# A change to a kernel

A Trainium2 kernel in raw Bass. Each change is traced through the code before it is run; then its result is given, and at the end why.

## The inputs

From the reference program:

~~~python
D_MODEL = 1024
BATCH = 1
SEQ = 256
DEPTH = 2
N_MEM = 256
EPS = 1e-6
ATTN_HEADS = 8
ATTN_KV_HEADS = 2
ATTN_REP = ATTN_HEADS // ATTN_KV_HEADS
ATTN_HEAD_DIM = 64
ATTN_WIDTH = ATTN_HEADS * ATTN_HEAD_DIM
ATTN_KV_WIDTH = ATTN_KV_HEADS * ATTN_HEAD_DIM
WINDOW = 128
ATTN_BLOCK = 128
S5_WIDTH = 512
S5_GROUP = 16
S5_GROUPS = S5_WIDTH // S5_GROUP
S5_STATE = 64
S5_DT_MIN = 0.001
S5_DT_MAX = 0.1
SSD_INNER = D_MODEL
SSD_HEAD_DIM = 64
SSD_HEADS = SSD_INNER // SSD_HEAD_DIM
SSD_GROUPS = 2
SSD_STATE = 64
SSD_CONV = 4
SSD_CHUNK = 128
SSD_CONV_DIM = SSD_INNER + 2 * SSD_GROUPS * SSD_STATE
N_BRANCH = 3
IN_COLS = ATTN_WIDTH + 2 * ATTN_KV_WIDTH + S5_WIDTH + SSD_INNER + SSD_CONV_DIM + SSD_HEADS + N_BRANCH * D_MODEL
XA_HEADS = 4
XA_HEAD_DIM = 64
XA_WIDTH = XA_HEADS * XA_HEAD_DIM
PEER_HEADS = 8
PEER_KEY_DIM = 256
PEER_N_KEYS = 128
PEER_N_EXPERTS = PEER_N_KEYS * PEER_N_KEYS
PEER_TOPK = 16
PEER_TOKEN_BLOCK = 128
~~~

The reference program's inputs, by name, type and shape:

~~~text
x: float32 [1, 256, 1024]
mem: float32 [1, 256, 1024]
norm_mix: float32 [2, 1024]
w_in: float32 [2, 1024, 6672]
attn_sinks: float32 [2, 8]
s5_lambda_re: float32 [2, 32, 64]
s5_lambda_im: float32 [2, 32, 64]
s5_log_dt: float32 [2, 32]
s5_b_re: float32 [2, 32, 64, 16]
s5_b_im: float32 [2, 32, 64, 16]
s5_c_re: float32 [2, 32, 16, 64]
s5_c_im: float32 [2, 32, 16, 64]
s5_d: float32 [2, 512]
s5_glu_a: float32 [2, 512, 1024]
s5_glu_b: float32 [2, 512, 1024]
ssd_conv_w: float32 [2, 4, 1280]
ssd_conv_b: float32 [2, 1280]
ssd_dt_bias: float32 [2, 16]
ssd_a_log: float32 [2, 16]
ssd_d: float32 [2, 16]
ssd_norm: float32 [2, 1024]
w_attn_out: float32 [2, 512, 1024]
w_ssd_out: float32 [2, 1024, 1024]
w_o: float32 [2, 1024, 1024]
norm_xattn: float32 [2, 1024]
norm_mem: float32 [2, 1024]
xa_wq: float32 [2, 1024, 256]
xa_wkv: float32 [2, 1024, 512]
xa_wo: float32 [2, 256, 1024]
norm_ffn: float32 [2, 1024]
peer_wq: float32 [2, 1024, 2048]
peer_k1: float32 [2, 128, 128]
peer_k2: float32 [2, 128, 128]
peer_u: float32 [2, 16384, 1024]
peer_v: float32 [2, 16384, 1024]
norm_final: float32 [1024]
~~~

## The kernel

This version passes the check below. Parts that the changes do not touch are left out, as marked.

~~~python
from contextlib import ExitStack
import math
import numpy as np
import concourse.bass as bass
from concourse import mybir
from concourse.alu_op_type import AluOpType as ALU
F32, F32R, U32, I32 = mybir.dt.float32, mybir.dt.float32r, mybir.dt.uint32, mybir.dt.int32
ACT = mybir.ActivationFunctionType
AX = mybir.AxisListType
P = 128
D = 1024
SEQ = 256
TT = SEQ // P
KT = D // P
HALF = 512
EPS = 1e-6
HEADS, KVH, REP, HD = 8, 2, 4, 64
# ... lines 18 to 20 left out
PH, TOPK, NKEYS = 8, 16, 128
EXPERTS = NKEYS * NKEYS
MAGIC = 12582912.0
TWO_PI = 6.283185
FAR = 1e30
UNIT = 1024
RING = 4
U_QKVUX, U_XK, U_XV, U_Z, U_GAB, U_ATTN, U_GC, U_GLU, U_SSD, U_WO, U_XQ, U_XO = (
    0, 20, 22, 24, 32, 48, 52, 60, 68, 76, 84, 86)
UNITS = 88
J_QKVUX, J_XK, J_XV, J_Z, J_GAB, J_ATTN, J_GC, J_GLU, J_SSD, J_WO, J_XQ, J_XO = (
    0, 10, 11, 12, 16, 24, 28, 32, 40, 44, 48, 49)
JOBS = 53
UNITS_OF_JOB = ([2 * n + 2 for n in range(10)] + [22, 24] + [28, 28, 32, 32] + [34 + 2 * n for n in range(8)]
                + [49, 50, 51, 52] + [54, 56, 58, 60] + [61 + n for n in range(8)] + [70, 72, 74, 76]
                + [80, 80, 84, 84] + [86] + [87, 87, 88, 88])
# ... lines 37 to 43 left out
NPAR = _at
# ... lines 45 to 49 left out
NCONST = _at
SLOTS = 8
ROW = 2 * D
class Signal:
    def __init__(self, sem, per, pre=0):
        self.sem, self.per, self.pre = sem, per, pre
    def at(self, layer, k):
        return layer * self.per + (k + self.pre)
def build(nc, depth, x_d, mem_d, units_d, wq_d, par_d, const_d, gffn_d, gfin_d, table_d, memT_d, out_d):
    ctx = ExitStack()
    with ctx:
        def sb(name, shape, dt=F32):
            return ctx.enter_context(nc.sbuf_tensor(name, shape, dt))
        def sig(name, per, pre=0):
            return Signal(ctx.enter_context(nc.semaphore(name)), per, pre)
        const = sb("const", [P, NCONST])
        par = sb("par", [P, NPAR])
# ... lines 67 to 71 left out
        b_hi, b_lo = sb("b_hi", [P, KT, SEQ], F32R), sb("b_lo", [P, KT, SEQ], F32R)
        wdt_hi, wdt_lo = sb("wdt_hi", [P, P], F32R), sb("wdt_lo", [P, P], F32R)
        arena = sb("arena", [P, SLOTS * ROW])
        gates = sb("gates", [P, 16 * SEQ])
        zs = sb("zs", [P, TT, D])
        uT = sb("uT", [P, 4, SEQ])
        gnat = uT[:, :, :].rearrange("p a b -> p (a b)")
        kvx = sb("kvx", [P, 2 * HALF])
        small = sb("small", [P, 800])
        def cst(name):
            return const[:, CCOLS[name][0]:CCOLS[name][1]]
        def pr(name):
            return par[:, COLS[name][0]:COLS[name][1]]
        def cut(t, start, *shape):
            n = int(np.prod(shape))
            v = t[:, start:start + n]
            if len(shape) == 2:
                v = v.rearrange("p (a b) -> p a b", b=shape[1])
            if len(shape) == 3:
                v = v.rearrange("p (a b c) -> p a b c", b=shape[1], c=shape[2])
            return v
        ident, later, upto = cst("ident"), cst("later"), cst("upto")
        sc0, sc1 = cut(gates, 0, HEADS, P), cut(gates, 1024, HEADS, 2 * P)
        pT0 = cut(gates, 3072, HEADS * P)
        pT1 = cut(arena, 8992, TT, HEADS * P)
        gT = cut(gates, 0, 16, SEQ)
        qT, kT, vN = cut(arena, 4896, REP, SEQ), cut(arena, 5920, SEQ), cut(arena, 2048, TT, P)
        kxT, vx = cut(kvx, 0, 2, SEQ), cut(kvx, HALF, TT, SEQ)
        memT = cut(arena, 7968, KT, SEQ)
        Zr, Zi, Cr, Ci = (cut(arena, 512 * i, S5TILES, 32) for i in range(4))
        Zflat = [cut(arena, 512 * i, 4 * P) for i in range(2)]
        xbcT, xbcC = cut(arena, 2304, 10, SEQ + 3), cut(arena, 13824, 10, SEQ)
        bb = cut(arena, 15136, 3, 256)
        S5N = 4 * SEQ
        rot_r, rot_i, tmp1, tmp2 = (cut(arena, 4896 + i * S5N, 4, SEQ) for i in range(4))
        sn, cs = [cut(arena, 8992 + i * S5N, 4, SEQ) for i in (0, 2)], [cut(arena, 8992 + i * S5N, 4, SEQ) for i in (1, 3)]
        phi, turn = cut(arena, 13088, 4, SEQ), cut(arena, 14112, 4, SEQ)
        xflat = xn[:, :, :].rearrange("p a b -> p (a b)")
        xr_, xi_ = cut(xflat, 0, 4, SEQ), cut(xflat, S5N, 4, SEQ)
        xsn, xdt = cut(arena, 0, TT, D), cut(arena, 2048, TT, D)
        adU, decayE = cut(arena, 4096, SSDH, P), cut(arena, 6144, SSDH, P)
        xdec, bN, s0 = cut(arena, 8192, D), cut(arena, 9216, P), cut(arena, 9344, HALF)
        cbm, ytmp = cut(arena, 9856, 4, P), cut(arena, 10368, D)
        sgate = cut(arena, 8192, 2, HALF)
        mergedT = cut(arena, 11392, KT, SEQ)
# ... lines 117 to 129 left out
        def tiny(*shape):
            n = int(np.prod(shape))
            _free[0] += n
            assert _free[0] <= 798
            return cut(small, _free[0] - n, *shape)
# ... lines 135 to 141 stand in the diff
        act_dot, act_gelu, act_w = tiny(16), tiny(16), tiny(16)
# ... lines 143 to 145 left out
        e_i = sb("e_i", [P, 16], I32)
# ... lines 147 to 157 left out
        psum = ctx.enter_context(nc.psum_tensor("psum", [P, 8, HALF], F32))
        PJ, M = [psum[:, i, :] for i in range(2)], [psum[:, i, :] for i in range(2, 8)]
        const_in = sig("const_in", 0, 0)
        x_in, mem_in = sig("x_in", 0), sig("mem_in", 0)
        par_in = sig("par_in", 16)
# ... lines 163 to 167 left out
        ms_ready, root_ready = sig("ms_ready", 4, 1), sig("root_ready", 4, 1)
        xn_ready = sig("xn_ready", 8, 2)
        xT_full, hT_ready = sig("xT_full", 16, 4), sig("hT_ready", 16, 4)
        hi_ready, lo_ready, unit_used = sig("hi_ready", UNITS), sig("lo_ready", UNITS), sig("unit_used", UNITS)
        proj_free = [sig("proj_free0", 27), sig("proj_free1", 26)]
        score_full, score_read = sig("score_full", 4), sig("score_read", 1)
        max_ready, exp_ready, p_ready = sig("max_ready", 2), sig("exp_ready", 2), sig("p_ready", 2)
# ... lines 175 to 182 stand in the diff
        bu_full, bu_read, state_ready, y_full = sig("bu_full", 4), sig("bu_read", 4), sig("state_ready", 4), sig("y_full", 4)
        ys5_pre, ys5_gelu, ys5_ready = sig("ys5_pre", 4), sig("ys5_gelu", 1), sig("ys5_ready", 1)
# ... lines 185 to 189 left out
        cb_full, cb_ready = sig("cb_full", 1), sig("cb_ready", 1)
# ... lines 191 to 197 stand in the diff
        hn_ready = sig("hn_ready", 1)
# ... lines 199 to 205 left out
        row_used = sig("row_used", PH * TT * TOPK)
        peer_added = sig("peer_added", PH * TT)
        gather_go = sig("gather_go", 0)
        routed = sig("routed", PH)
# ... lines 210 to 220 stand in the diff
            sp.dma_start(memT_d.rearrange("p (k t) -> p k t", k=KT), memT0).then_inc(memT_out.sem, 16)
            sp.wait_ge(memT_out.sem, 16)
            with sp.Fori(0, depth) as L:
                sp.wait_ge(hT_ready.sem, hT_ready.at(L, 4))
# ... lines 225 to 296 left out
        def _(pe):
# ... lines 298 to 337 left out
            with pe.Fori(0, depth) as L:
# ... lines 339 to 355 left out
                def columns_T(j, n, src):
                    out = job(j)
                    for i in range(2):
                        tile_T(out[:, i * SEQ:(i + 1) * SEQ], unit(n + i), 0, KT, src).then_inc(unit_used.sem, 1)
                def narrow_T(j, n, k0):
                    out, w = job(j), unit(n)
                    for i in range(2):
                        m = tile_T(out[:, i * SEQ:(i + 1) * SEQ], w, i, 4, bT, k0)
                    m.then_inc(unit_used.sem, 1)
# ... lines 365 to 401 left out
                def s5_inputs(c):
                    if c == 0:
                        pe.wait_ge(zT_ready.sem, zT_ready.at(L, 2))
                    else:
                        pe.wait_ge(bu_read.sem, bu_read.at(L, c))
                    for part in range(2):
                        for b in range(4):
                            r = slice(32 * b, 32 * b + 32)
                            m = nc.tensor.matmul(M[b][:, part * SEQ:(part + 1) * SEQ], Zflat[part][r, c * P:(c + 1) * P],
                                                 uT[r, c, :], start=True, stop=True)
                    m.then_inc(bu_full.sem, 1)
                def s5_outputs(c):
                    pe.wait_ge(state_ready.sem, state_ready.at(L, c + 1))
                    if c >= 2:
                        pe.wait_ge(ys5_pre.sem, ys5_pre.at(L, c - 1))
                    for part, (mat, val) in enumerate(((Cr, xr_), (Ci, xi_))):
                        for b in range(4):
                            m = nc.tensor.matmul(M[4 + c % 2][32 * b:32 * b + 32, 0:SEQ], mat[:, 4 * c + b, :],
# ... lines 420 to 432 stand in the diff
                        k = (kt % 4) * SEQ
                        m = product(out[:, tt * SEQ:(tt + 1) * SEQ], both(bT, ALLP, kt, slice(tt * P, (tt + 1) * P)),
# ... lines 435 to 448 stand in the diff
                        t = nc.tensor.transpose(M[2 + G][:, j * P:(j + 1) * P], sc0[:, 4 * G + j, :], ident)
                    t.then_inc(pT_full.sem, 1)
                pe.wait_ge(ys5_pre.sem, ys5_pre.at(L, 4))
# ... lines 452 to 538 left out
                for g in range(2):
                    m = nc.tensor.matmul(M[g][:, :], xbcC[64 * g:64 * g + 64, 9, P:SEQ], s0[64 * g:64 * g + 64, :],
# ... lines 541 to 549 stand in the diff
# ... lines 550 to 592 left out
        def _(act):
            A = nc.scalar.activation
# ... lines 595 to 601 stand in the diff
                A(hs, frac, ACT.Sin, scale=TWO_PI / 2)
                act.drain()
# ... lines 604 to 609 stand in the diff
                    for n in range(made[0], min(upto, UNITS)):
                        act.wait_ge(unit_in[n % RING].sem, unit_in[n % RING].at(L, 16 * (n // RING + 1)))
                        if n >= RING:
                            act.wait_ge(unit_used.sem, unit_used.at(L, n - RING + 1))
                        A(w_hi[:, n % RING, :], ring[:, n % RING, :], ACT.Copy).then_inc(hi_ready.sem, 1)
                        made[0] = n + 1
                def evac(j, out, func=ACT.Copy, **kw):
                    weights_hi(UNITS_OF_JOB[j] + 3)
                    act.wait_ge(unit_used.sem, unit_used.at(L, UNITS_OF_JOB[j]))
                    n = out.shape
                    src = PJ[j % 2][:, :] if len(n) == 2 else PJ[j % 2][:, :].rearrange("p (a b) -> p a b", a=n[1])
                    A(out, src, func, **kw).then_inc(proj_free[j % 2].sem, 1)
# ... lines 622 to 637 stand in the diff
                        A(phi[:, b, :], cst("time"), ACT.Copy, scale=th2pi[:, 4 * c + b:4 * c + b + 1])
                    act.drain()
                    A(turn, phi, ACT.Copy, bias=MAGIC).then_inc(phi_ready.sem, 1)
                def trig(c):
                    act.wait_ge(frac_ready.sem, frac_ready.at(L, c + 1))
# ... lines 643 to 655 stand in the diff
                    for h in range(HEADS):
# ... lines 657 to 685 stand in the diff
# ... lines 686 to 720 left out
                for n in range(4):
                    freed = proj_free[(J_ATTN + n) % 2]
                    act.wait_ge(freed.sem, freed.at(L, (J_ATTN + n) // 2 + 1))
                    evac(J_GC + n, gT[:, 2 * n:2 * n + 2, :], ACT.Sigmoid)
# ... lines 725 to 735 stand in the diff
                norm_root(ms_ready.at(L, 3), 1)
# ... lines 737 to 744 left out
                for tt in range(TT):
                    for kb in range(TT):
                        act.wait_ge(pTx_full.sem, pTx_full.at(L, 2 * tt + kb + 1))
# ... lines 748 to 754 stand in the diff
                def peer_out(h):
                    act.wait_ge(qh_full.sem, qh_full.at(L, h + 1))
                    A(qh, PJ[0][:, :].rearrange("p (a t) -> p a t", a=2), ACT.Copy).then_inc(qh_ready.sem, 1)
                    act.wait_ge(sk_full.sem, sk_full.at(L, h + 1))
                    A(sk, PJ[1][:, :].rearrange("p (r k) -> p r k", r=4), ACT.Copy).then_inc(sk_ready.sem, 1)
                def peer_exp(h, tt):
                    act.wait_ge(top_ready.sem, top_ready.at(L, h * TT + (tt + 1)))
# ... lines 762 to 768 stand in the diff
                        A(act_gelu[:, k:k + 1], act_dot[:, k:k + 1], ACT.Gelu_apprx_tanh)
                        act.drain()
                        A(act_w[:, k:k + 1], act_gelu[:, k:k + 1], ACT.Copy, scale=gcur[:, tt, k:k + 1])
                        act.drain()
                        if n >= 4:
                            act.wait_ge(row_used.sem, row_used.at(L, h * (TT * TOPK) + (n - 3)))
# ... lines 775 to 793 stand in the diff
        def _(dve):
            V = nc.vector
# ... lines 796 to 807 stand in the diff
                for tt in range(TT):
                    if gain is None:
                        TS(xn[:, tt, :], src[:, tt, :], rstd[:, tt:tt + 1], None, ALU.mult).then_inc(xn_ready.sem, 1)
# ... lines 811 to 822 stand in the diff
                        src = M[2 * tt + half][:, :].rearrange("p (i t) -> p i t", i=4)
                        if gain is None:
                            i = cut_in_two(h_hi[:, ks, ts], h_lo[:, ks, ts], src)
                        else:
                            TTn(h_hi[:, ks, ts], src, bc(gain[:, ks], 2, [P, 4, P]), ALU.mult)
                            dve.drain()
                            for k in range(4):
                                kt = 4 * half + k
# ... lines 831 to 838 stand in the diff
                for half in range(2):
                    dve.wait_ge(xT_full.sem, 2 * tt + half + 1)
# ... lines 841 to 843 left out
# ... lines 844 to 868 stand in the diff
                    V.max(topv[:, r, 0:8], sk[:, r, :])
# ... lines 870 to 920 left out
            def publish(L, h, tt):
# ... lines 922 to 925 left out
                V.tensor_copy(idx[:, tt, :], idx_next[:, tt, :]).then_inc(idx_ready.sem, 1)
                dve.drain()
# ... lines 928 to 936 stand in the diff
                        s = k % SLOTS
                        dve.wait_ge(row_in[s].sem, row_in[s].at(L, h * (16 * TT * TOPK // SLOTS) + 16 * (n // SLOTS + 1)))
# ... lines 939 to 947 left out
                        if more and k == 7:
# ... lines 949 to 954 stand in the diff
                        i = TTn(x[:, tt, c], x[:, tt, c], M[2 * tt + half][:, :], ALU.add)
# ... lines 956 to 958 left out
# ... lines 959 to 984 stand in the diff
                TS(nr, ar, -1.0, None, ALU.add)
# ... lines 986 to 1007 left out
# ... lines 1008 to 1013 stand in the diff
# ... lines 1014 to 1028 left out
                dve.drain()
# ... lines 1030 to 1052 stand in the diff
                        ys5_pre.sem, 1)
                for c in range(4):
# ... lines 1055 to 1057 left out
                    TTn(rot_r, br, C, ALU.mult)
# ... lines 1059 to 1066 stand in the diff
                    dve.drain()
                    for v in (rot_r, rot_i):
# ... lines 1069 to 1074 stand in the diff
                    TTn(xr_, rot_r, C, ALU.mult)
                    TTn(tmp1, rot_i, S, ALU.mult)
                    TTn(xi_, rot_r, S, ALU.mult)
                    TTn(tmp2, rot_i, C, ALU.mult)
# ... lines 1079 to 1086 stand in the diff
                dve.wait_ge(proj_free[0].sem, proj_free[0].at(L, 5))
                V.tensor_copy(eid[:, 1:2], layer_base)
                dve.drain()
                for k in range(4):
                    for c in range(10):
                        src = xbcT[:, c, k:k + SEQ]
                        if k == 0:
                            TS(xbcC[:, c, :], src, cw[:, c, 0:1], pr("convb")[:, c:c + 1], ALU.mult, ALU.add)
                        else:
# ... lines 1096 to 1108 stand in the diff
                TTn(dts, M[5][:, 0:32].rearrange("p (t h) -> p t h", t=TT), bc(pr("dtb"), 1, [P, TT, 16]), ALU.add)
                dve.drain()
                TS(sp_d, dts, -1.0, None, ALU.mult)
# ... lines 1112 to 1117 stand in the diff
                TS(sp_a, sp_d, -1.0, 1e-30, ALU.add, ALU.add)
# ... lines 1119 to 1136 left out
                for c in range(2):
# ... lines 1138 to 1165 left out
                    if c == 1:
# ... lines 1167 to 1170 left out
                                "p (h d) -> p h d", h=8), bc(eac1[:, 8 * g:8 * g + 8], 2, [P, 8, HD]), ALU.mult)
# ... lines 1172 to 1191 stand in the diff
                    TTn(yv, PJ[(J_SSD + i) % 2][:, :].rearrange("p (a t) -> p a t", a=2),
                        gT[:, 2 * i:2 * i + 2, :], ALU.mult).then_inc(proj_free[(J_SSD + i) % 2].sem, 1)
# ... lines 1194 to 1222 left out
                for tt in range(TT):
                    dve.wait_ge(ox_full.sem, ox_full.at(L, tt + 1))
# ... lines 1225 to 1230 stand in the diff
                dve.drain()
                dve.wait_ge(gnat_in.sem, gnat_in.at(L, 16))
# ... lines 1233 to 1239 stand in the diff
                    routing_halves(0, tt)
# ... lines 1241 to 1250 stand in the diff
            dve.wait_ge(gnat_in.sem, gnat_in.at(depth, 16))
# ... lines 1252 to 1266 left out
def lay_out(a, depth):
    f = lambda n: np.asarray(a[n])[:depth]
    w_in = f("w_in")
    L = depth
# ... lines 1271 to 1273 left out
    def by_tiles(w, per):
        t = tiles(w)
        l, n, p, k, c = t.shape
        return t.reshape(l, n // per, per, p, k * c).transpose(0, 1, 3, 2, 4).reshape(l, n // per, P, UNIT)
# ... lines 1278 to 1283 left out
    u, z, xbc = w_in[:, :, 768:1280], w_in[:, :, 1280:2304], w_in[:, :, 2304:3584]
# ... lines 1285 to 1291 stand in the diff
# ... lines 1292 to 1297 left out
    par = np.zeros((L + 1, P, NPAR), np.float32)
# ... lines 1299 to 1339 left out
~~~

## The check

Each version is built for the chip and then run in the instruction-level simulator with its race detector on. The run must end, and the outputs must be finite and agree with the reference within bounds. A version can fail by a data race, a semaphore race, a deadlock, NaN or inf, wrong values, a read of memory that it has not written, or a refusal by the build. The simulator fills memory that was never written with NaN and refuses most reads of bytes that still belong to an earlier tile.

## Change 1, to the kernel above

~~~diff
--- before.py
+++ after.py
@@ -135,7 +135,7 @@
         ssq, ms, root, rstd = tiny(2), tiny(2), tiny(2), tiny(2)
         mx, nmx, sums, sinkd, esink = tiny(2, 8), tiny(2, 8), tiny(2, 8), tiny(2, 8), tiny(2, 8)
         dts5, la, th, mag, ar, ai, nr, den, wr, wi, t16a, t16b, th2pi = (tiny(16) for _ in range(13))
-        ang, e_n, e_f, e_p, sn16, cs16 = (tiny(16) for _ in range(6))
+        ang, e_n, e_f, e_p, sn16, cs16, hs16 = (tiny(16) for _ in range(7))
         dts, ad, sp_a, sp_e, sp_l, sp_d = (tiny(TT, 16) for _ in range(6))
         nega, dec0, eac1 = tiny(16), tiny(16), tiny(16)
         mxx, sumx = tiny(2, 4), tiny(2, 4)
@@ -175,8 +175,9 @@
         pT_full, pT_ready = sig("pT_full", 6), sig("pT_ready", 6)
         o_full, oT_ready = sig("o_full", 2), sig("oT_ready", 2)
         memT_in, hm_ready, wdt_ready = sig("memT_in", 16), sig("hm_ready", 1), sig("wdt_ready", 1)
+        wdt_rounded = sig("wdt_rounded", 1)
         memT_made, memT_out = sig("memT_made", 0), sig("memT_out", 0)
-        s5_arg, s5_trig = sig("s5_arg", 1), sig("s5_trig", 1)
+        s5_arg, s5_trig = sig("s5_arg", 1, 1), sig("s5_trig", 1, 1)
         bb_ready, frames_ready = sig("bb_ready", 1), sig("frames_ready", 1)
         zT_full, zT_ready = sig("zT_full", 2), sig("zT_ready", 2)
         phi_ready, frac_ready, trig_ready = sig("phi_ready", 4), sig("frac_ready", 4), sig("trig_ready", 4)
@@ -191,7 +192,7 @@
         adU_ready, diff_full, decay_ready = sig("adU_ready", 2), sig("diff_full", 8), sig("decay_ready", 8)
         w_ready, xdec_ready, yd_full, yd_read = sig("w_ready", 2), sig("xdec_ready", 1), sig("yd_full", 2), sig("yd_read", 2)
         s0_full, s0_ready, yo_full = sig("s0_full", 1), sig("s0_ready", 1), sig("yo_full", 1)
-        sg_ready, sg_used = sig("sg_ready", 4), sig("sg_used", 4)
+        sg_used = sig("sg_used", 4)
         merged_ready = sig("merged_ready", 1)
         sx_full, mxx_ready, expx_ready, px_ready = sig("sx_full", 2), sig("mxx_ready", 2), sig("expx_ready", 2), sig("px_ready", 2)
         pTx_full, pTx_ready, ox_full, ox_ready = sig("pTx_full", 4), sig("pTx_ready", 4), sig("ox_full", 2), sig("ox_ready", 2)
@@ -210,11 +211,11 @@
         block = ctx.enter_context(nc.Block())
         @block.sync
         def _(sp):
-            sp.dma_start(const[:, :], const_d).then_inc(const_in.sem, 16)
+            sp.dma_start(par[:, :], par_d[0]).then_inc(par_in.sem, 16)
             sp.dma_start(arena[:, 0:TT * D].rearrange("p (t d) -> p t d", t=TT),
                          mem_d.rearrange("b (t p) d -> p (b t) d", p=P)).then_inc(mem_in.sem, 16)
             sp.dma_start(x[:, :, :], x_d.rearrange("b (t p) d -> p (b t) d", p=P)).then_inc(x_in.sem, 16)
-            sp.dma_start(par[:, :], par_d[0]).then_inc(par_in.sem, 16)
+            sp.dma_start(const[:, :], const_d).then_inc(const_in.sem, 16)
             for n in range(RING):
                 sp.dma_start(ring[:, n, :], units_d[n]).then_inc(unit_in[n].sem, 16)
             sp.wait_ge(memT_made.sem, 1)
@@ -420,13 +421,18 @@
                                                  val[:, b, :], start=(part == 0), stop=(part == 1))
                     m.then_inc(y_full.sem, 1)
                 s5_inputs(0)
-                for n in range(5, 7):
+                columns_T(J_QKVUX + 5, U_QKVUX + 10, hT)
+                s5_inputs(1)
+                for n in range(6, 8):
                     columns_T(J_QKVUX + n, U_QKVUX + 2 * n, hT)
-                s5_inputs(1)
-                for n in range(7, 10):
+                s5_outputs(0)
+                s5_inputs(2)
+                for n in range(8, 10):
                     columns_T(J_QKVUX + n, U_QKVUX + 2 * n, hT)
+                s5_outputs(1)
                 pe.wait_ge(hm_ready.sem, hm_ready.at(L, 1))
                 columns_T(J_XK, U_XK, bT)
+                s5_inputs(3)
                 out, halves = job(J_XV), (unit(U_XV), unit(U_XV + 1))
                 for tt in range(TT):
                     for kt in range(KT):
@@ -435,14 +441,10 @@
                                     both(halves[kt // 4], ALLP, slice(k, k + SEQ)), kt == 0, kt == KT - 1)
                         if tt == TT - 1 and kt % 4 == 3:
                             m.then_inc(unit_used.sem, 1)
-                s5_outputs(0)
-                s5_inputs(2)
+                s5_outputs(2)
                 rows_N([job(J_Z), job(J_Z + 1)], U_Z, 4, 2, HALF, hT)
-                s5_outputs(1)
-                s5_inputs(3)
+                s5_outputs(3)
                 rows_N([job(J_Z + 2), job(J_Z + 3)], U_Z + 4, 4, 2, HALF, hT)
-                s5_outputs(2)
-                s5_outputs(3)
                 pe.wait_ge(p_ready.sem, p_ready.at(L, 1))
                 for G in range(KVH):
                     for j in range(REP):
@@ -541,9 +543,11 @@
                                          start=True, stop=True)
                 m.then_inc(yo_full.sem, 1)
                 pe.wait_ge(ys5_ready.sem, ys5_ready.at(L, 1))
-                for i in range(8):
+                for i in range(4):
                     narrow_T(J_GLU + i, U_GLU + i, 4)
                 transposes(lambda k: xn_ready.at(L, 2 + k), xT_full)
+                for i in range(4, 8):
+                    narrow_T(J_GLU + i, U_GLU + i, 4)
                 pe.wait_ge(hT_ready.sem, hT_ready.at(L, 8))
                 for i in range(4):
                     columns_T(J_SSD + i, U_SSD + 2 * i, hT)
@@ -595,7 +599,6 @@
             def norm_root(need, done):
                 act.wait_ge(ms_ready.sem, need)
                 A(root, ms, ACT.Sqrt).then_inc(root_ready.sem, 1)
-            norm_root(1, 1)
             def sin_cos(frac, s, c, hs, sign):
                 A(s, frac, ACT.Sin, scale=sign * TWO_PI)
                 act.drain()
@@ -604,6 +607,11 @@
                 A(hs, hs, ACT.Square)
                 act.drain()
                 return A(c, hs, ACT.Copy, scale=-2.0, bias=1.0)
+            def s5_angles(need):
+                act.wait_ge(s5_arg.sem, need)
+                sin_cos(ang, sn16, cs16, hs16, 1.0).then_inc(s5_trig.sem, 1)
+            s5_angles(1)
+            norm_root(1, 1)
             with act.Fori(0, depth) as L:
                 made = [0]
                 def weights_hi(upto):
@@ -622,16 +630,7 @@
                 act.wait_ge(par_in.sem, par_in.at(L, 16))
                 weights_hi(RING)
                 norm_root(ms_ready.at(L, 1), 1)
-                A(wdt_hi[:, :], pr("wdt"), ACT.Copy)
-                act.wait_ge(s5_arg.sem, s5_arg.at(L, 1))
-                sin_cos(ang, sn16, cs16, e_p, 1.0).then_inc(s5_trig.sem, 1)
-                evac(0, qT[:, 0:2, :], scale=HD ** -0.5)
-                evac(1, qT[:, 2:4, :], scale=HD ** -0.5)
-                weights_hi(UNITS_OF_JOB[2] + 3)
-                act.wait_ge(unit_used.sem, unit_used.at(L, UNITS_OF_JOB[2]))
-                A(kT, PJ[0][:, 0:SEQ], ACT.Copy)
-                A(vN, PJ[0][:, SEQ:2 * SEQ].rearrange("p (a b) -> p a b", a=TT), ACT.Copy).then_inc(
-                    proj_free[0].sem, 1)
+                A(wdt_hi[:, :], pr("wdt"), ACT.Copy).then_inc(wdt_rounded.sem, 1)
                 def turns(c):
                     act.drain()
                     for b in range(4):
@@ -643,13 +642,23 @@
                     if c >= 2:
                         act.wait_ge(state_ready.sem, state_ready.at(L, c - 1))
                     sin_cos(turn, sn[c % 2], cs[c % 2], turn, -1.0).then_inc(trig_ready.sem, 1)
+                turns(0)
+                trig(0)
+                evac(0, qT[:, 0:2, :], scale=HD ** -0.5)
+                evac(1, qT[:, 2:4, :], scale=HD ** -0.5)
+                weights_hi(UNITS_OF_JOB[2] + 3)
+                act.wait_ge(unit_used.sem, unit_used.at(L, UNITS_OF_JOB[2]))
+                A(kT, PJ[0][:, 0:SEQ], ACT.Copy)
+                A(vN, PJ[0][:, SEQ:2 * SEQ].rearrange("p (a b) -> p a b", a=TT), ACT.Copy).then_inc(
+                    proj_free[0].sem, 1)
+                turns(1)
                 evac(3, uT[:, 0:2, :])
                 evac(4, uT[:, 2:4, :])
                 for part in range(2):
                     act.wait_ge(zT_full.sem, zT_full.at(L, part + 1))
                     A(Zflat[part], M[part][:, :], ACT.Copy).then_inc(zT_ready.sem, 1)
-                act.wait_ge(bb_ready.sem, bb_ready.at(L, 1))
-                turns(0)
+                trig(1)
+                turns(2)
                 for tt in range(TT):
                     act.wait_ge(max_ready.sem, max_ready.at(L, tt + 1))
                     s = (sc0, sc1)[tt]
@@ -657,29 +666,25 @@
                         A(s[:, h, :], s[:, h, :], ACT.Exp, bias=nmx[:, tt, h:h + 1], accum_out=sums[:, tt, h:h + 1])
                     A(esink[:, tt, :], sinkd[:, tt, :], ACT.Exp).then_inc(exp_ready.sem, 1)
                     evac(5 + tt, xbcT[:, 2 * tt:2 * tt + 2, 3:3 + SEQ])
-                trig(0)
-                turns(1)
                 evac(7, xbcT[:, 4:6, 3:3 + SEQ])
+                trig(2)
+                turns(3)
                 evac(8, xbcT[:, 6:8, 3:3 + SEQ])
-                trig(1)
-                turns(2)
                 evac(9, xbcT[:, 8:10, 3:3 + SEQ])
+                trig(3)
                 evac(J_XK, kxT)
                 evac(J_XV, vx)
-                trig(2)
-                turns(3)
                 evac(J_Z, zs[:, 0, 0:HALF], ACT.Silu)
                 evac(J_Z + 1, zs[:, 1, 0:HALF], ACT.Silu)
-                trig(3)
+                act.wait_ge(ys5_pre.sem, ys5_pre.at(L, 4))
+                A(b_hi[:, 4:8, :], uT[:, :, :], ACT.Gelu_apprx_tanh)
+                act.drain()
+                A(uT[:, :, :], uT[:, :, :], ACT.Gelu_apprx_tanh).then_inc(ys5_gelu.sem, 1)
                 evac(J_Z + 2, zs[:, 0, HALF:D], ACT.Silu)
                 evac(J_Z + 3, zs[:, 1, HALF:D], ACT.Silu)
                 for G in range(2):
                     act.wait_ge(pT_full.sem, pT_full.at(L, G + 1))
                     A(pT0[:, G * HALF:(G + 1) * HALF], M[2 + G][:, :], ACT.Copy).then_inc(pT_ready.sem, 1)
-                act.wait_ge(ys5_pre.sem, ys5_pre.at(L, 4))
-                A(b_hi[:, 4:8, :], uT[:, :, :], ACT.Gelu_apprx_tanh)
-                act.drain()
-                A(uT[:, :, :], uT[:, :, :], ACT.Gelu_apprx_tanh).then_inc(ys5_gelu.sem, 1)
                 act.wait_ge(dt_arg.sem, dt_arg.at(L, 1))
                 A(sp_e, sp_a, ACT.Exp, scale=-1.0)
                 A(nega, pr("alog"), ACT.Exp).then_inc(dt_exp.sem, 1)
@@ -725,11 +730,9 @@
                 for i in range(4):
                     if i >= 2:
                         act.wait_ge(sg_used.sem, sg_used.at(L, i - 1))
-                    evac(J_GLU + 2 * i + 1, sgate[:, i % 2, :], ACT.Sigmoid)
-                    act.drain()
-                    A(small[:, 799:800], small[:, 799:800], ACT.Copy).then_inc(sg_ready.sem, 1)
-                    act.drain()
-                norm_root(ms_ready.at(L, 2), 1)
+                    evac(J_GLU + 2 * i, sgate[:, i % 2, :], ACT.Sigmoid)
+                    if i == 0:
+                        norm_root(ms_ready.at(L, 2), 1)
                 weights_hi(U_WO + 3)
                 act.wait_ge(merged_ready.sem, merged_ready.at(L, 1))
                 weights_hi(U_XQ + 3)
@@ -748,7 +751,6 @@
                         A(pTx[:, tt, :, :].rearrange("p h k -> p (h k)")[:, kb * HALF:(kb + 1) * HALF],
                           M[(4, 0)[tt] + kb][:, :], ACT.Copy).then_inc(pTx_ready.sem, 1)
                 assert made[0] == UNITS
-                norm_root(ms_ready.at(L, 4), 1)
                 def peer_hi(h):
                     act.wait_ge(wq_in.sem, wq_in.at(L, h * 16 + 16))
                     A(w_hi[:, 0:2, :], wq, ACT.Copy).then_inc(wq_hi.sem, 1)
@@ -762,7 +764,7 @@
                     A(gnext[:, tt, :], gnext[:, tt, :], ACT.Exp, accum_out=psum16[:, tt:tt + 1])
                     A(small[:, 799:800], small[:, 799:800], ACT.Copy).then_inc(topexp_ready.sem, 1)
                     act.drain()
-                def peer_weights(h, tt, more):
+                def peer_weights(h, tt, more, convert):
                     for k in range(TOPK):
                         n = tt * TOPK + k
                         act.wait_ge(dot_ready.sem, dot_ready.at(L, h * (TT * TOPK) + (n + 1)))
@@ -775,19 +777,28 @@
                         A(diag[:, k % 4, :], ident, ACT.Copy, scale=act_w[:, k:k + 1]).then_inc(diag_ready.sem, 1)
                         if k == 12 and more:
                             peer_exp(h + 1, tt)
+                        if k == 10 and convert and tt == 0:
+                            peer_hi(h + 2)
+                    if not more and tt == 0:
+                        s5_angles(s5_arg.at(L, 1))
+                def peer_of(h, convert):
+                    peer_out(h + 1)
+                    for tt in range(TT):
+                        peer_weights(h, tt, True, convert)
+                    act.wait_ge(row_used.sem, row_used.at(L, (h + 1) * (TT * TOPK)))
+                    A(small[:, 798:799], small[:, 798:799], ACT.Copy)
+                act.wait_ge(unit_used.sem, unit_used.at(L, U_XO))
                 peer_hi(0)
+                norm_root(ms_ready.at(L, 4), 1)
                 peer_out(0)
                 peer_exp(0, 0)
                 peer_exp(0, 1)
-                with act.Fori(0, PH - 1) as h:
-                    peer_hi(h + 1)
-                    peer_out(h + 1)
-                    for tt in range(TT):
-                        peer_weights(h, tt, True)
-                    act.wait_ge(row_used.sem, row_used.at(L, (h + 1) * (TT * TOPK)))
-                    A(small[:, 798:799], small[:, 798:799], ACT.Copy)
-                for tt in range(TT):
-                    peer_weights(PH - 1, tt, False)
+                peer_hi(1)
+                with act.Fori(0, PH - 2) as h:
+                    peer_of(h, True)
+                peer_of(PH - 2, False)
+                for tt in range(TT):
+                    peer_weights(PH - 1, tt, False, False)
                 act.drain()
             norm_root(ms_ready.at(depth, 1), 1)
         @block.vector
@@ -796,12 +807,13 @@
             TS, TTn, STT = V.tensor_scalar, V.tensor_tensor, V.scalar_tensor_tensor
             def bc(ap, axis, shape):
                 return ap.unsqueeze(axis).to_broadcast(shape)
-            def norm(src, root_at, gain=None, extra=None):
+            def norm_sums(src):
                 for tt in range(TT):
                     V.tensor_tensor_reduce(out=xn[:, tt, :], in0=src[:, tt, :], in1=src[:, tt, :], scale=1.0, scalar=0.0,
                                            op0=ALU.mult, op1=ALU.add, accum_out=ssq[:, tt:tt + 1])
                 dve.drain()
                 TS(ms, ssq, 1.0 / D, EPS, ALU.mult, ALU.add).then_inc(ms_ready.sem, 1)
+            def norm_rows(src, root_at, gain=None):
                 dve.wait_ge(root_ready.sem, root_at)
                 V.reciprocal(rstd, root)
                 dve.drain()
@@ -811,12 +823,15 @@
                     else:
                         i = STT(xn[:, tt, :], src[:, tt, :], rstd[:, tt:tt + 1], gain, ALU.mult, ALU.mult)
                         i.then_inc(xn_ready.sem, 1)
+            def norm(src, root_at, gain=None):
+                norm_sums(src)
+                norm_rows(src, root_at, gain)
             def cut_in_two(hi, lo, v):
                 V.tensor_copy(hi, v)
                 dve.drain()
                 return TTn(lo, v, hi.bitcast(F32), ALU.subtract)
-            def norm_T(full_at, gain):
-                for tt in range(TT):
+            def norm_T(full_at, gain, tiles=range(TT)):
+                for tt in tiles:
                     for half in range(2):
                         dve.wait_ge(xT_full.sem, full_at(2 * tt + half + 1))
                         ks, ts = slice(4 * half, 4 * half + 4), slice(tt * P, (tt + 1) * P)
@@ -831,8 +846,40 @@
                                 i = STT(h_lo[:, kt, ts], src[:, k, :], gain[:, kt:kt + 1],
                                         h_hi[:, kt, ts].bitcast(F32), ALU.mult, ALU.subtract)
                         i.then_inc(hT_ready.sem, 1)
+            def exp_exact(out, z):
+                TS(e_n, z, 1.4426950408889634, MAGIC, ALU.mult, ALU.add)
+                dve.drain()
+                TS(e_n, e_n, MAGIC, -126.0, ALU.subtract, ALU.max)
+                dve.drain()
+                TS(e_n, e_n, 127.0, None, ALU.min)
+                dve.drain()
+                STT(e_f, e_n, -0.693359375, z, ALU.mult, ALU.add)
+                dve.drain()
+                STT(e_f, e_n, 2.12194440e-4, e_f, ALU.mult, ALU.add)
+                TS(e_i[:, :], e_n, 127.0, 8388608.0, ALU.add, ALU.mult)
+                dve.drain()
+                TS(e_p, e_f, 1.0 / 5040, None, ALU.mult)
+                for c in (1 / 720, 1 / 120, 1 / 24, 1 / 6, 0.5, 1.0):
+                    dve.drain()
+                    STT(e_p, e_p, c, e_f, ALU.add, ALU.mult)
+                dve.drain()
+                STT(out, e_p, 1.0, e_i[:, :].bitcast(F32), ALU.add, ALU.mult)
+                dve.drain()
+            def s5_small():
+                exp_exact(dts5, pr("ldt"))
+                TTn(la, pr("lr"), dts5, ALU.mult)
+                TTn(th, pr("li"), dts5, ALU.mult)
+                dve.drain()
+                TS(th2pi, th, 1.0 / (2 * math.pi), None, ALU.mult)
+                dve.drain()
+                TS(t16a, th2pi, MAGIC, MAGIC, ALU.add, ALU.subtract)
+                dve.drain()
+                TTn(ang, th2pi, t16a, ALU.subtract).then_inc(s5_arg.sem, 1)
+                exp_exact(mag, la)
             V.memset(layer_base, 0.0)
             V.memset(small[:, 798:800], 0.0)
+            dve.wait_ge(par_in.sem, 16)
+            s5_small()
             dve.wait_ge(mem_in.sem, 16)
             norm(memN, 1)
             for tt in range(TT):
@@ -844,25 +891,6 @@
             V.tensor_copy(eid[:, 3:4], layer_base).then_inc(memT_made.sem, 1)
             dve.wait_ge(const_in.sem, 16)
             dve.wait_ge(x_in.sem, 16)
-            def exp_exact(out, z):
-                TS(e_n, z, 1.4426950408889634, MAGIC, ALU.mult, ALU.add)
-                dve.drain()
-                TS(e_n, e_n, MAGIC, -126.0, ALU.subtract, ALU.max)
-                dve.drain()
-                TS(e_n, e_n, 127.0, None, ALU.min)
-                dve.drain()
-                STT(e_f, e_n, -0.693359375, z, ALU.mult, ALU.add)
-                dve.drain()
-                STT(e_f, e_n, 2.12194440e-4, e_f, ALU.mult, ALU.add)
-                TS(e_i[:, :], e_n, 127.0, 8388608.0, ALU.add, ALU.mult)
-                dve.drain()
-                TS(e_p, e_f, 1.0 / 5040, None, ALU.mult)
-                for c in (1 / 720, 1 / 120, 1 / 24, 1 / 6, 0.5, 1.0):
-                    dve.drain()
-                    STT(e_p, e_p, c, e_f, ALU.add, ALU.mult)
-                dve.drain()
-                STT(out, e_p, 1.0, e_i[:, :].bitcast(F32), ALU.add, ALU.mult)
-                dve.drain()
             def routing_halves(h, tt):
                 for half in range(2):
                     r = 2 * tt + half
@@ -928,9 +956,7 @@
             def query_rest(L, h):
                 dve.wait_ge(wq_hi.sem, wq_hi.at(L, h + 1))
                 TTn(w_lo[:, 0:TT, :], wq, w_hi[:, 0:TT, :].bitcast(F32), ALU.subtract).then_inc(wq_lo.sem, 1)
-            def peer_head(L, h, more):
-                if more:
-                    query_rest(L, h + 1)
+            def peer_head(L, h, more, convert):
                 for tt in range(TT):
                     for k in range(TOPK):
                         n = tt * TOPK + k
@@ -949,6 +975,11 @@
                             routing_pairs(h + 1, tt)
                         if more and k == 11:
                             routing_experts(h + 1, tt)
+                        if convert and tt == 0 and k == 13:
+                            query_rest(L, h + 2)
+                        if not more and tt == 0 and k == 3:
+                            dve.wait_ge(par_in.sem, par_in.at(L, 32))
+                            s5_small()
                     for half in range(2):
                         c = slice(half * HALF, (half + 1) * HALF)
                         dve.wait_ge(row_used.sem, row_used.at(L, h * (TT * TOPK) + (tt + 1) * TOPK))
@@ -959,26 +990,18 @@
             with dve.Fori(0, depth) as L:
                 dve.drain()
                 norm(x, root_ready.at(L, 1))
-                dve.wait_ge(par_in.sem, par_in.at(L, 16))
                 norm_T(lambda k: xT_full.at(L, k), pr("g_mix"))
-                exp_exact(dts5, pr("ldt"))
-                TTn(la, pr("lr"), dts5, ALU.mult)
-                TTn(th, pr("li"), dts5, ALU.mult)
-                dve.drain()
-                TS(th2pi, th, 1.0 / (2 * math.pi), None, ALU.mult)
-                dve.drain()
-                TS(t16a, th2pi, MAGIC, MAGIC, ALU.add, ALU.subtract)
-                dve.drain()
-                TTn(ang, th2pi, t16a, ALU.subtract)
-                exp_exact(mag, la)
-                V.tensor_copy(e_f, ang).then_inc(s5_arg.sem, 1)
+                def fractions(c):
+                    dve.wait_ge(phi_ready.sem, phi_ready.at(L, c + 1))
+                    STT(turn, turn, MAGIC, phi, ALU.subtract, ALU.subtract).then_inc(frac_ready.sem, 1)
+                fractions(0)
                 TTn(t16a, pr("lr"), pr("lr"), ALU.mult)
                 TTn(t16b, pr("li"), pr("li"), ALU.mult)
                 dve.drain()
                 TTn(den, t16a, t16b, ALU.add)
                 dve.drain()
                 V.reciprocal(den, den)
-                dve.wait_ge(s5_trig.sem, s5_trig.at(L, 1))
+                dve.wait_ge(s5_trig.sem, s5_trig.at(L, 0))
                 TTn(ar, mag, cs16, ALU.mult)
                 TTn(ai, mag, sn16, ALU.mult)
                 dve.drain()
@@ -1008,6 +1031,7 @@
                 TTn(b3(bb[:, 2, :]), bre, wi3, ALU.mult)
                 dve.drain()
                 TTn(bb[:, 1, :], bb[:, 1, :], bb[:, 2, :], ALU.add).then_inc(bb_ready.sem, 1)
+                dve.wait_ge(wdt_rounded.sem, wdt_rounded.at(L, 1))
                 TTn(wdt_lo[:, :], pr("wdt"), wdt_hi[:, :].bitcast(F32), ALU.subtract).then_inc(wdt_ready.sem, 1)
                 for G in range(KVH):
                     dve.wait_ge(score_full.sem, score_full.at(L, G + 1))
@@ -1030,23 +1054,12 @@
                 for tt in range(TT):
                     TTn(sinkd[:, tt, :], pr("sinks"), mx[:, tt, :], ALU.subtract)
                     TS(nmx[:, tt, :], mx[:, tt, :], -1.0, None, ALU.mult).then_inc(max_ready.sem, 1)
+                fractions(1)
                 dve.wait_ge(memT_in.sem, memT_in.at(L, 16))
                 TTn(memT, memT, bc(pr("g_mem"), 2, [P, KT, SEQ]), ALU.mult)
                 dve.drain()
                 cut_in_two(b_hi[:, :, :], b_lo[:, :, :], memT).then_inc(hm_ready.sem, 1)
                 dve.drain()
-                def fractions(c):
-                    dve.wait_ge(phi_ready.sem, phi_ready.at(L, c + 1))
-                    STT(turn, turn, MAGIC, phi, ALU.subtract, ALU.subtract).then_inc(frac_ready.sem, 1)
-                fractions(0)
-                for tt in range(TT):
-                    dve.wait_ge(exp_ready.sem, exp_ready.at(L, tt + 1))
-                    TTn(sums[:, tt, :], sums[:, tt, :], esink[:, tt, :], ALU.add)
-                    dve.drain()
-                    V.reciprocal(sums[:, tt, :], sums[:, tt, :])
-                    dve.drain()
-                    s = (sc0, sc1)[tt]
-                    TTn(s, s, bc(sums[:, tt, :], 2, [P, HEADS, P * (tt + 1)]), ALU.mult).then_inc(p_ready.sem, 1)
                 def s5_out(c):
                     dve.wait_ge(y_full.sem, y_full.at(L, c + 1))
                     STT(uT[:, c, :], uT[:, c, :], pr("s5d")[:, c:c + 1], M[4 + c % 2][:, 0:SEQ], ALU.mult, ALU.add).then_inc(
@@ -1059,8 +1072,6 @@
                     TTn(tmp1, br, S, ALU.mult)
                     TTn(tmp2, bi, S, ALU.mult)
                     TTn(rot_i, bi, C, ALU.mult).then_inc(bu_read.sem, 1)
-                    if c < 3:
-                        fractions(c + 1)
                     dve.drain()
                     TTn(rot_r, rot_r, tmp2, ALU.add)
                     TTn(rot_i, rot_i, tmp1, ALU.subtract)
@@ -1069,6 +1080,8 @@
                         for b in range(4):
                             V.tensor_tensor_scan(v[:, b, :], mag[:, 4 * c + b:4 * c + b + 1].to_broadcast([P, SEQ]),
                                                  v[:, b, :], 0.0, ALU.mult, ALU.add)
+                    if c < 2:
+                        fractions(c + 2)
                     if c >= 1:
                         s5_out(c - 1)
                     dve.drain()
@@ -1079,8 +1092,16 @@
                     dve.drain()
                     TTn(xr_, xr_, tmp1, ALU.subtract)
                     TTn(xi_, xi_, tmp2, ALU.add).then_inc(state_ready.sem, 1)
-                    dve.drain()
-                s5_out(3)
+                    if c == 0:
+                        for tt in range(TT):
+                            dve.wait_ge(exp_ready.sem, exp_ready.at(L, tt + 1))
+                            TTn(sums[:, tt, :], sums[:, tt, :], esink[:, tt, :], ALU.add)
+                            dve.drain()
+                            V.reciprocal(sums[:, tt, :], sums[:, tt, :])
+                            dve.drain()
+                            s = (sc0, sc1)[tt]
+                            TTn(s, s, bc(sums[:, tt, :], 2, [P, HEADS, P * (tt + 1)]), ALU.mult).then_inc(p_ready.sem, 1)
+                    dve.drain()
                 V.memset(xbcT[:, :, 0:3], 0.0)
                 cw = pr("convw").rearrange("p (c k) -> p c k", k=4)
                 dve.wait_ge(proj_free[1].sem, proj_free[1].at(L, 5))
@@ -1096,13 +1117,14 @@
                             i = STT(xbcC[:, c, :], src, cw[:, c, k:k + 1], xbcC[:, c, :], ALU.mult, ALU.add)
                             if k == 3 and c in (4, 9):
                                 i.then_inc(conv_ready.sem, 1)
+                    if k == 0:
+                        s5_out(3)
                     dve.drain()
                 def attention_out(tt):
                     dve.wait_ge(o_full.sem, o_full.at(L, tt + 1))
                     ts = slice(tt * P, (tt + 1) * P)
                     cut_in_two(b_hi[:, 0:4, ts], b_lo[:, 0:4, ts],
                                M[4][:, :].rearrange("p (j t) -> p j t", j=4)).then_inc(oT_ready.sem, 1)
-                attention_out(0)
                 dve.wait_ge(ys5_gelu.sem, ys5_gelu.at(L, 1))
                 TTn(b_lo[:, 4:8, :], uT[:, :, :], b_hi[:, 4:8, :].bitcast(F32), ALU.subtract).then_inc(ys5_ready.sem, 1)
                 dve.wait_ge(dt_full.sem, dt_full.at(L, 1))
@@ -1112,6 +1134,7 @@
                 dve.drain()
                 TTn(sp_a, sp_d, dts, ALU.max).then_inc(dt_arg.sem, 1)
                 TS(dts, dts, 0.0, None, ALU.max)
+                attention_out(0)
                 dve.wait_ge(dt_exp.sem, dt_exp.at(L, 1))
                 TS(sp_d, sp_e, 1.0, None, ALU.add).then_inc(dt_one.sem, 1)
                 dve.drain()
@@ -1172,20 +1195,27 @@
                         dve.drain()
                         TTn(xn[:, 1, :], xn[:, 1, :], ytmp, ALU.add)
                         dve.drain()
+                def s5_branch(i):
+                    jb, ja = J_GLU + 2 * i, J_GLU + 2 * i + 1
+                    dve.wait_ge(proj_free[jb % 2].sem, proj_free[jb % 2].at(L, jb // 2 + 1))
+                    dve.wait_ge(unit_used.sem, unit_used.at(L, UNITS_OF_JOB[ja]))
+                    TTn(ytmp[:, 0:HALF], PJ[ja % 2][:, :], sgate[:, i % 2, :], ALU.mult).then_inc(proj_free[ja % 2].sem, 1)
+                    dve.drain()
+                    yv = ytmp[:, 0:HALF].rearrange("p (a t) -> p a t", a=2)
+                    TTn(yv, yv, gT[:, 8 + 2 * i:10 + 2 * i, :], ALU.mult).then_inc(sg_used.sem, 1)
+                    dve.drain()
+                    m = mergedT[:, 2 * i:2 * i + 2, :]
+                    TTn(m, m, yv, ALU.add)
+                    dve.drain()
                 TTn(zs[:, :, :], xn[:, :, :], zs[:, :, :], ALU.mult)
-                for i in range(4):
-                    dve.wait_ge(sg_ready.sem, sg_ready.at(L, i + 1))
-                    dve.wait_ge(unit_used.sem, unit_used.at(L, UNITS_OF_JOB[J_GLU + 2 * i]))
-                    TTn(ytmp[:, 0:HALF], PJ[0][:, :], sgate[:, i % 2, :], ALU.mult).then_inc(proj_free[0].sem, 1)
-                    dve.drain()
-                    TTn(ytmp[:, 0:HALF].rearrange("p (a t) -> p a t", a=2), ytmp[:, 0:HALF].rearrange(
-                        "p (a t) -> p a t", a=2), gT[:, 8 + 2 * i:10 + 2 * i, :], ALU.mult).then_inc(sg_used.sem, 1)
-                    dve.drain()
-                    TTn(mergedT[:, 2 * i:2 * i + 2, :], mergedT[:, 2 * i:2 * i + 2, :],
-                        ytmp[:, 0:HALF].rearrange("p (a t) -> p a t", a=2), ALU.add)
-                    dve.drain()
-                norm(zs, root_ready.at(L, 2))
-                norm_T(lambda k: xT_full.at(L, 4 + k), pr("g_ssd"))
+                dve.drain()
+                norm_sums(zs)
+                s5_branch(0)
+                norm_rows(zs, root_ready.at(L, 2))
+                s5_branch(1)
+                for tt in range(TT):
+                    norm_T(lambda k: xT_full.at(L, 4 + k), pr("g_ssd"), (tt,))
+                    s5_branch(2 + tt)
                 for i in range(4):
                     dve.wait_ge(unit_used.sem, unit_used.at(L, UNITS_OF_JOB[J_SSD + i]))
                     yv = ytmp[:, 0:HALF].rearrange("p (a t) -> p a t", a=2)
@@ -1225,6 +1255,7 @@
                     ts = slice(tt * P, (tt + 1) * P)
                     cut_in_two(b_hi[:, 0:2, ts], b_lo[:, 0:2, ts],
                                M[2 + tt][:, 0:2 * P].rearrange("p (j t) -> p j t", j=2)).then_inc(ox_ready.sem, 1)
+                query_rest(L, 0)
                 for c in range(2):
                     for tt in range(TT):
                         add_to_x(J_XO + 2 * c + tt, tt, c)
@@ -1233,7 +1264,6 @@
                 V.tensor_copy(eid[:, 3:4], layer_base)
                 norm(x, root_ready.at(L, 4), gain=gnat)
                 norm_T(lambda k: xT_full.at(L, 12 + k), None)
-                query_rest(L, 0)
                 dve.wait_ge(sk_ready.sem, sk_ready.at(L, 1))
                 V.tensor_copy(eid[:, 0:1], layer_base).then_inc(hn_ready.sem, 1)
                 for tt in range(TT):
@@ -1241,10 +1271,13 @@
                     routing_pairs(0, tt)
                     routing_experts(0, tt)
                     publish(L, 0, tt)
-                with dve.Fori(0, PH - 1) as h:
-                    peer_head(L, h, True)
-                    dve.drain()
-                peer_head(L, PH - 1, False)
+                query_rest(L, 1)
+                with dve.Fori(0, PH - 2) as h:
+                    peer_head(L, h, True, True)
+                    dve.drain()
+                peer_head(L, PH - 2, True, False)
+                dve.drain()
+                peer_head(L, PH - 1, False, False)
                 dve.drain()
                 TS(layer_base, layer_base, float(EXPERTS), None, ALU.add)
                 dve.drain()
@@ -1285,7 +1318,7 @@
     wdt, gat = w_in[:, :, 3584:3600], w_in[:, :, 3600:6672]
     wao = f("w_attn_out").reshape(L, KVH, REP, HD, D).transpose(0, 2, 1, 3, 4).reshape(L, 512, D)
     wkv = f("xa_wkv")
-    glu = np.stack([by_tiles(f("s5_glu_a"), 2), by_tiles(f("s5_glu_b"), 2)], 2).reshape(L, -1, P, UNIT)
+    glu = np.stack([by_tiles(f("s5_glu_b"), 2), by_tiles(f("s5_glu_a"), 2)], 2).reshape(L, -1, P, UNIT)
     units = np.concatenate([
         by_tiles(np.concatenate([q, k, v, u, xbc], 2), 1), by_tiles(wkv[:, :, :256], 1), by_rows(wkv[:, :, 256:], 4, 256),
         by_rows(z, 2, 512), by_tiles(gat[:, :, :2 * D], 1), by_tiles(wao, 2), by_tiles(gat[:, :, 2 * D:], 1), glu,
~~~

### Trace

1. The hunks, in order.
- `tiny`: adds `hs16` (16 columns of `small`).
- Signals: adds `wdt_rounded`, gives `s5_arg` and `s5_trig` pre=1, drops `sg_ready`.
- SP: `par` loads first and `const` later.
- PE: `s5_inputs`/`s5_outputs` are spread among jobs 5 to Z; the SSD transposes move between GLU jobs 3 and 4.
- ACT prologue: adds `s5_angles(1)`. ACT layer: `turns(0)`, `trig(0)` move before `evac(0)`; `turns(1..3)` and `trig(1..3)` move earlier; the `bb_ready` wait goes; the gelu moves before Z+2; GLU sigmoid takes even jobs.
- ACT peer: `peer_hi` runs one head further ahead, `s5_angles` runs in the last head, and `norm_root` 4 moves.
- DVE: `norm` is split, `exp_exact`/`s5_small` run in the prologue and last head, `fractions(0)` follows `norm_T`, `fractions(1)` precedes the memory product, the softmax scaling moves into scan c=0, `s5_out(3)` moves into the convolution, and there is a new `s5_branch`.
- Host: GLU a and b swap order.

2. `hs16` and the space. The assert is `_free[0] <= 798`. Some `tiny` calls are left out, so the total cannot be formed. `hs16` replaces `e_p` as ACT's scratch; ACT's `sin_cos` writes it before squaring it, with a drain between.

3. Semaphore values for the angles. With pre=1, `at(L,1)` is L+2 and `at(L,0)` is L+1. The prologue increments `s5_arg` and `s5_trig` to 1, and layer 0's DVE waits for `s5_trig` ≥ 1. The last head of layer 0 raises `s5_arg` to 2, ACT waits for 2, and layer 1's DVE waits for 2. The counts agree for every L.

4. Parameters. The prologue waits `par_in` ≥ 16. The last head waits `par_in.at(L, 32)` = 16L+32, which equals `at(L+1, 16)`, so the removed wait at the layer's start is covered. The final layer needs one more load; `par = np.zeros((L + 1, P, NPAR)` provides the row, but the SP line that loads it is left out.

5. Does ACT's `turns(0)` read `th2pi` and `time` too soon? `th2pi` is written and drained before `TTn(ang, ...).then_inc(s5_arg.sem, 1)`, and ACT has passed that wait in `s5_angles`. The constant follows from `norm_root(ms_ready.at(L, 1), 1)`, since DVE waits `const_in` before the layer loop. Both reads are ordered.

6. `wdt_lo` once relied on `s5_trig` for `wdt_hi`. The new `wdt_rounded.at(L, 1)` = L+1, incremented by the rounding instruction itself, takes over that duty.

7. Which arena bytes does the early `trig(0)` write? `S5N` is 4·256 = 1024. `sn` is `cut(arena, 8992 + i * S5N, ...)` for i in (0, 2), and `cs` for (1, 3). So `sn[0]` is columns 8992 to 10016, `cs[0]` 10016 to 11040, `sn[1]` 11040 to 12064, `cs[1]` 12064 to 13088. `phi` is 13088 to 14112 and `turn` 14112 to 15136; `bb` starts at 15136. `turns(0)` therefore misses `bb`, and the removed `bb_ready` wait does no harm in that range.

8. What else is live at 8992 to 10016? `memT = cut(arena, 7968, KT, SEQ)` holds 8·256 = 2048 columns, 7968 to 10016. Its upper half, tiles kt = 4 to 7, is exactly `sn[0]`. Before the change, `fractions(0)` came after `hm_ready` and its drain, so `trig(0)`, which waits `frac_ready`, wrote `sn[0]` only once `memT` was finished with.

9. Is `memT` finished with at the new place? DVE now runs `norm_T(...)`, then `fractions(0)`, then much later `fractions(1)`, `dve.wait_ge(memT_in.sem, memT_in.at(L, 16))` and `TTn(memT, memT, ...)`. ACT runs `turns(0)`, `trig(0)`, `evac(0)`, and `turns(1)`. `fractions(1)` needs `phi_ready` ≥ 2 from `turns(1)`, which ACT issues after `trig(0)`. The sines are thus written before DVE's product reads `memT`, without any use of `memT` in between.

10. Could the fill of `memT` come safely on one side? SP begins each layer with `sp.wait_ge(hT_ready.sem, hT_ready.at(L, 4))`; the load line itself is left out and is not altered. ACT's `trig(0)` waits only `frac_ready` 1, and no printed ACT line waits `memT_in`. The fill cannot wait for `trig_ready` in the old code, where `trig(0)` depended on `fractions(0)` after the `memT_in` wait; that would have been a cycle. DVE's `fractions(0)` does not wait for `memT_in` either. DMA and ACT are separate agents with only semaphores between them, so the fill and `A(s, frac, ACT.Sin, ...)` on the shared 1024 columns appear unordered.

11. Could either order be right anyway? If the fill lands first, the sines replace memory tiles 4 to 7, and `b_hi`, `b_lo` take sines. If it lands second, it replaces `sn[0]`, which scan c=0 reads as S. DVE's in-place gain product also overwrites `sn[0]` before scan 0. No timing gives a correct result.

12. The PE reorder. `s5_inputs(3)` waits `bu_read.at(L, 3)`, incremented by scan c=2. That scan needs `trig(2)`, which ACT issues after `evac(7)` and which waits `state_ready` 1. Scan 0 does not depend on PE's later jobs, and `fractions(2)` precedes `state_ready` 1. No cycle shows.

13. GLU parity. `J_GLU` = 32, so the gate now uses bank `PJ[0]`; ACT frees `proj_free[0]` and DVE frees `proj_free[1]`. For job 32 DVE waits `proj_free[0].at(L, 17)`, the seventeenth even job. The host swap matches the new order.

14. Peer prefetch. `peer_hi(0)` overwrites `w_hi` slots 0 and 1; `unit_used` ≥ 86 says units 84 and 85 were consumed. `peer_hi(1)` follows `peer_out(0)`, which waits `qh_full` 1 for the first query product. Heads 2 to 7 come from the six loop trips. The counts fit.

15. The first fault met is in layer 0: the early `trig(0)` against the `memT` fill on arena columns 8992 to 10016. Wrong values would follow too, but the race detector should object first. The one reservation is the unseen load line: if some hidden wait ordered the fill, the failure would show as wrong values instead. The forecast is a data race.

Verdict before the run: it fails with a data race (chance of passing: 4 in 100).

### Result

The version failed with a data race.

~~~text
RaceCondition: Single-core race (core 0)
WRITE(arena) without proper synchronization with prior op WRITE(arena) that updates memT_in to 16, but this WRITE only waited on memT_in >= 0. The prior op is SDMA packets on HWDGE queue of SP (qSPDynamicHW) engines 0,1,2,3,4,5,6,7,8,9,10,11,12,13,14,15 (#9 on engine 0).
Prior Instruction I-73 :  SP DMACopy wait:S[hT_ready]>=R[SP_tmp_70] out=[dt.float32@arena_set+7968:[[16384, 128], [1, 2048]]] in=[dt.float32@memT_scratch_set:[[2048, 128], [1, 2048]]] queue=qSPDynamicHW mode=Copy oob_is_err=True cce_op=AluOpType.bypass single_packet=False ant_dge_precooked=True  update:S[memT_in]+=16
Current Instruction I-5118 : ACT Activation wait:S[frac_ready]>=R[Activation_tmp_5115] out=[dt.float32@arena_set+8992:[[16384, 128], [1, 1024]]] in=[dt.float32@arena_set+14112:[[16384, 128], [1, 1024]], 0, -6.283185, 0] func=ActivationFunctionType.Sin 
~~~

## Trying a fix

Step 10 found this fault: I-73 is the `memT` fill (`arena_set+7968`, 2048 columns), and I-5118 is the early `trig(0)` sine into `sn[0]` (8992, 1024 columns), with `memT_in >= 0`. Both values must stay live together, so `memT` needs other bytes: `tmp1` and `tmp2` are idle until scan 0.

~~~diff
--- before.py
+++ after.py
@@ -98,5 +98,5 @@
         qT, kT, vN = cut(arena, 4896, REP, SEQ), cut(arena, 5920, SEQ), cut(arena, 2048, TT, P)
         kxT, vx = cut(kvx, 0, 2, SEQ), cut(kvx, HALF, TT, SEQ)
-        memT = cut(arena, 7968, KT, SEQ)
+        memT = cut(arena, 6944, KT, SEQ)
         Zr, Zi, Cr, Ci = (cut(arena, 512 * i, S5TILES, 32) for i in range(4))
         Zflat = [cut(arena, 512 * i, 4 * P) for i in range(2)]
~~~

The fill and gain product now take columns 6944 to 8992, clear of `kT`, which ends at 6176, and of the sines from 8992. DVE writes `tmp1` and `tmp2` only in scan 0, after the product and its drain. No count or space total changes. The risk is a left-out view using 6944 to 7968 early in a layer, or a second fault in this large change that the first one hid. A pass is more likely than not. Chance of passing: 72 in 100.

The patched version passed the check.

The run confirms that the move cures the fault in the simulator; the patched version was not run on a chip. It adds no wait and gives up nothing of the change. The forecast says "only in scan 0", but the scan body writes `tmp1` and `tmp2` for every c; scan 0 is merely the first in a layer. That they are idle before it rested partly on left-out lines. No printed line calls for another mend.

## Why change 1 failed

A DMA's write is ordered before another agent's write to the same bytes by a wait for its full completion count, direct or through a third engine. Before the change that third engine was DVE: `fractions(0)` stood after its `memT_in` wait, the split of `memT` and a drain, so `frac_ready` carried the order to ACT.

A chip would be harmed (not run): the Trainium skill (DMA: Bandwidth & Descriptors) makes the completion semaphore the ordering for a DMA. By the code, the sines precede the gain product, so either landing order corrupts `memT` or `sn[0]`.

The trace in hindsight. The forecast was right, and steps 8 to 10 decided it.

Step 10 and the reservation in step 15 rested on the unprinted load line; I-73, waiting only `hT_ready`, shows that no wait of the load itself put it behind the sines. Step 2's total and step 4's last parameter load also rested on left-out lines; the patched version, which keeps both, passed the check. That pass also covers the reorderings of steps 12 to 14 in the simulator, since the patch leaves them unchanged.

To carry over. When a change moves a producer earlier in a kernel that carves overlapping views from one arena, recompute the column range it writes and find which wait kept it behind the other view's DMA fill and last read.
